# Transformer blocks with sparse, memory and latent attention, convolution and gated recurrence

A Trainium2 kernel in Tile, and a series of changes to it. Each change is traced through the code, then its result is given.

Most fp32 matmul operands are split into a rounded part and a remainder, and `mm3` sums three matmul products of such pairs into a PSUM bank. Working tiles come from pools whose tags are slots: `new` and `free` pass tags through the lists `free2` and `free8`, `load` rotates weights through three "wh" and three "wl" slots, and PSUM tags "mm", "S", "T" and "o" have three, two, two and one bank. In `block1` the generators `values` and `blocks` are stepped in turn, so that their matmuls interleave. The recurrence works by doubling levels: `hgrn_level` packs keys of even blocks with queries of odd blocks, `hgrn_heads` multiplies them into the weights `aa`, and decay factors in `fs` scale them for the next level. Semaphores, slot releases and waits are derived from the order in which the code accesses each tile.

## The inputs

The reference program's inputs, by name, type and shape:

~~~text
x: float32 [1, 512, 1024]
w_in: float32 [1, 1024, 6192]
conv_w: float32 [1, 3, 512]
w_conv_out: float32 [1, 512, 1024]
cmp_pos_k: float32 [1, 32, 64]
cmp_w1_k: float32 [1, 2048, 256]
cmp_w2_k: float32 [1, 256, 64]
cmp_pos_v: float32 [1, 32, 64]
cmp_w1_v: float32 [1, 2048, 256]
cmp_w2_v: float32 [1, 256, 64]
w_attn_out: float32 [1, 1024, 1024]
w_o: float32 [1, 1024, 1024]
g_mix: float32 [1, 1024]
g_ffn: float32 [1, 1024]
w_gate: float32 [1, 1024, 2816]
w_up: float32 [1, 1024, 2816]
w_down: float32 [1, 2816, 1024]
g_final: float32 [1024]
mem_2: float32 [1, 256, 1024]
positions_2: int32 [1, 512]
norm_mix_2: float32 [1, 1024]
norm_mem_2: float32 [1, 1024]
w_in_2: float32 [1, 1024, 3264]
q_a_norm_2: float32 [1, 384]
w_uq_2: float32 [1, 384, 768]
kv_a_norm_2: float32 [1, 256]
w_ukv_2: float32 [1, 256, 1024]
mla_q_norm_2: float32 [1, 192]
mla_k_norm_2: float32 [1, 192]
hg_lb_logits_2: float32 [2, 512]
hg_out_norm_2: float32 [1, 512]
w_mem_kv_2: float32 [1, 1024, 1024]
mem_q_norm_2: float32 [1, 128]
mem_k_norm_2: float32 [1, 128]
mla_out_norm_2: float32 [1, 512]
mem_out_norm_2: float32 [1, 512]
w_out_2: float32 [1, 1536, 1024]
norm_ffn_2: float32 [1, 1024]
w_gate_2: float32 [1, 1024, 2816]
w_up_2: float32 [1, 1024, 2816]
w_down_2: float32 [1, 2816, 1024]
~~~

## The kernel

This version passes the check below. Parts that the changes do not touch are left out, as marked.

~~~python
import itertools
import math
from contextlib import ExitStack
import numpy as np
import concourse.bass as bass
import concourse.tile as tile
from concourse import mybir
F32 = mybir.dt.float32
F32R = mybir.dt.float32r
U8 = mybir.dt.uint8
I32 = mybir.dt.int32
AF = mybir.ActivationFunctionType
ALU = mybir.AluOpType
AX = mybir.AxisListType
PSUM = bass.MemoryType.PSUM
P = 128
S = 512
NT = S // P
D = 1024
KD = D // P
FF = 2816
NF = FF // P
EARLY = 3
FILL = [1, 0, 0, 0, 0, 0, 0, 1, 0, 0, 0, 1, 2, 2, 2, 2]
PLAIN = ((0, "g"), (0, "u"), (1, "g"), (1, "u"), (2, "g"), (3, "g"))
EPS = 1e-6
NEG = -1e30
GUARD = 1e29
LEVELS = (1, 2, 4, 8, 16, 32, 64)
MASKED = LEVELS[:5]
SHIFT = 1.5 * 2.0**23
def cut12(x):
    out = []
    for _ in range(3):
        e = 2.0 ** (math.floor(math.log2(x)) - 11)
        out.append(math.floor(x / e) * e)
        x -= out[-1]
    return out + [x]
class Stream:
    def __init__(self):
        self.unit, self.at, self.size = {}, {}, 0
    def add(self, name, a):
        self.unit[name] = a.reshape(P, -1)
    def lin(self, name, w, kts=None):
        k = w.shape[0] // P
        t = w.reshape(k, P, w.shape[1]).transpose(1, 0, 2)
        self.add(name, t if kts is None else t[:, kts])
    def quarters(self, name, w):
        k = w.shape[0] // P
        t = w.reshape(2, k // 2, P, 2, P).transpose(2, 3, 0, 1, 4)
        self.add(name, np.stack([t[:, i, j] for i, j in ((0, 1), (0, 0), (1, 0), (1, 1))], 1))
    def place(self, name):
        n = self.unit[name].shape[1]
        self.at[name] = self.size
        self.size += P * n
        return self.at[name], n
    def total(self):
        return sum(a.size for a in self.unit.values())
    def array(self):
        assert len(self.at) == len(self.unit)
        return np.concatenate([np.ascontiguousarray(self.unit[n]).reshape(-1) for n in self.at])
class Consts:
    def __init__(self):
        self.parts, self.at, self.n = [], {}, 0
    def add(self, name, a):
        a = np.ascontiguousarray(a, np.float32)
        self.at[name] = (self.n, a.shape[1])
        self.parts.append(a)
        self.n += a.shape[1]
    def vec(self, name, v):
        self.add(name, v.reshape(-1, P).T)
    def array(self):
        return np.ascontiguousarray(np.concatenate(self.parts, 1))
def layout(i):
# ... lines 75 to 112 left out
    def ffn(n, wg, wu, wd):
        for t, m in ((t, m) for t in range(NF) for m in "gu"):
            w = wg if m == "g" else wu
            if (t, m) in PLAIN:
                ws.lin(f"{n}{m}{t}", w[:, t * P : t * P + P])
            elif t % 2 == 0:
                ws.quarters(f"{n}{m}{t}", w[:, t * P : t * P + 2 * P])
        for t in range(8):
            for h, k in enumerate((slice(0, 8), slice(8, 16), slice(16, 22))):
                ws.lin(f"{n}d{t}{h}", wd[:, t * P : t * P + P], k)
# ... lines 123 to 140 left out
    for half in range(2):
        for m in range(2):
            ws.lin(f"mv{half}{m}", wmem[:, 512 + 256 * half : 768 + 256 * half], slice(4 * m, 4 * m + 4))
    for half in range(2):
        ws.lin(f"uq{half}", j["w_uq"][0][:, 384 * half : 384 * half + 384])
# ... lines 146 to 166 left out
    cs.vec("conv_w", i["conv_w"][0])
    for c in "kv":
        p = i["cmp_pos_" + c][0].reshape(2, 16, 64).transpose(0, 2, 1).reshape(P, 16)
        cs.add("pos_" + c, p)
    cs.add("ident", np.eye(P))
    t = np.arange(P)
    cs.add("causal", np.concatenate([np.zeros((P, 384)), np.where(t[None] <= t[:, None], 0, NEG)], 1))
    tt, n = np.arange(S).reshape(NT, P).T, np.arange(32)
    cs.add("cmpneg", np.where(n * 16 + 31 <= tt[:, :, None], 0, -NEG).reshape(P, NT * 32))
    def tiles(a):
        return a.T.reshape(-1, P, a.shape[0])
    arrays = {
        "cs": cs.array(),
        "masks": np.concatenate(
            [t[None] // m == (t[:, None] // m) ^ 1 for m in MASKED]
            + [t[None] < t[:, None], t[None] > t[:, None]], 1
        ).astype(np.float32),
        "pos": np.ascontiguousarray(j["positions"].reshape(NT, P).T),
        "mt": np.ascontiguousarray(tiles(j["mem"][0])),
        "xt": np.ascontiguousarray(tiles(i["x"][0])),
    }
    return arrays, ws, cs.at
class Ring:
    def __init__(self, k, n):
        self.k, self.at = k, 0
        self.slots = [k.free2.pop(0) for _ in range(n)]
    def new(self, n, shape=(P, S), dt=F32):
        self.at += 1
        tag = self.slots[self.at % len(self.slots)]
        return self.k.sp.tile(list(shape), dt, tag=tag, name=self.k.name(n))
    def close(self):
        self.k.free2 += self.slots
class Kernel:
    def __init__(self, ctx, tc, d, ws, cat):
        self.tc, self.nc, self.d, self.ws = tc, tc.nc, d, ws
        self.n = 0
        self.wl_engine = tc.nc.vector
        self.side = ("T", 2)
        self.banks = 0
        e = ctx.enter_context
        self.cp = e(tc.tile_pool(name="const", bufs=1))
        self.wp = e(tc.tile_pool(name="weights", bufs=1))
        self.sp = e(tc.tile_pool(name="slots", bufs=1))
        self.pp = e(tc.tile_pool(name="psum", bufs=1, space=PSUM))
# ... lines 211 to 215 left out
        self.cst = self.cp.tile([P, ncs], F32, name="cst")
        self.cat = cat
        self.c = {k: self.cst[:, a : a + n] for k, (a, n) in cat.items()}
        self.ident = self.c["ident"]
        self.zero = self.cp.tile([P, 1], F32, name="zero")
        nc.gpsimd.memset(self.zero, 0.0)
        self.halfpi = self.cp.tile([P, 1], F32, name="halfpi")
        nc.vector.memset(self.halfpi, math.pi / 2)
        self.ones = self.cp.tile([P, 1], F32, name="ones")
        nc.vector.memset(self.ones, 1.0)
    def pair_masks(self):
        nc = self.nc
        n = len(MASKED) + 2
        self.masks = self.cp.tile([P, n * P], U8, name="masks")
        for j in range(2):
            w = n * P // 2
            t = self.new("masks")
            nc.scalar.dma_start(t[:, :w], self.d["masks"][:, j * w : j * w + w])
            nc.gpsimd.tensor_copy(self.masks[:, j * w : j * w + w], t[:, :w])
            self.free(t)
    def name(self, n):
        self.n += 1
        return f"{n}_{self.n}"
    def new(self, n, shape=(P, S), dt=F32, big=False):
        tag = (self.free8 if big else self.free2).pop(0)
        n = self.name(n)
        t = self.sp.tile(list(shape), dt, tag=tag, name=n)
        self.tags[id(t)] = (tag, big, t)
        return t
    def free(self, *ts):
        for t in ts:
            tag, big, _ = self.tags.pop(id(t))
            (self.free8 if big else self.free2).append(tag)
    def ring(self, n):
        return Ring(self, n)
    def misc(self, n, shape=(P, S), dt=F32):
        return self.rm.new(n, shape, dt)
    def new8(self, n, dt=F32):
        return self.new(n, (P, 4, S), dt, True)
    def ps(self, tag, bufs, shape=(P, S)):
        return self.pp.tile(list(shape), F32, tag=tag, bufs=bufs, name=self.name(tag))
    def small(self, n, w, bufs=1, dt=F32):
        n1 = self.name(n)
        return self.cp.tile([P, w], dt, tag=n1 if bufs == 1 else f"{n}{w}", bufs=bufs, name=n1)
    def load(self, name, *dims):
        nc = self.nc
        off, n = self.ws.place(name)
        raw = self.wp.tile([P, n], F32, tag="raw", bufs=2, name=self.name("raw"))
        nc.sync.dma_start(raw, self.d["ws"][off : off + P * n].rearrange("(p n) -> p n", p=P))
        wh = self.wp.tile([P, n], F32R, tag="wh", bufs=3, name=self.name("wh"))
        wl = self.wp.tile([P, n], F32R, tag="wl", bufs=3, name=self.name("wl"))
        nc.scalar.copy(wh, raw)
        if self.wl_engine is nc.gpsimd:
            nc.scalar.activation(wl, wh.bitcast(F32), AF.Copy, scale=-1.0)
            nc.gpsimd.dma_start(wl, raw, accum_op=ALU.add)
        else:
            nc.vector.tensor_sub(wl, raw, wh.bitcast(F32))
        k = n // dims[-1]
        return tuple(w.rearrange("p (k c) -> p k c", k=k) for w in (wh, wl))
    def mm3(self, out, a, b, first=True, last=True):
        mm = self.nc.tensor.matmul
        mm(out, a[0], b[0], start=first, stop=False)
        mm(out, a[0], b[1], start=False, stop=False)
        mm(out, a[1], b[0], start=False, stop=last)
    def lin(self, w, x, out=None, first=True, last=True, k0=0):
        if out is None:
            out = self.ps("mm", 3)
        k = w[0].shape[1]
        for j in range(k):
            self.mm3(out, (w[0][:, j], w[1][:, j]), x[k0 + j], first and j == 0, last and j == k - 1)
        return out
    def split(self, h, l, src):
        self.nc.scalar.copy(h, src)
        self.nc.vector.tensor_sub(l, src, h.bitcast(F32))
    def split_gain(self, h, l, src, g):
        self.nc.scalar.activation(h, src, AF.Copy, scale=g)
        self.nc.vector.scalar_tensor_tensor(l, src, g, h.bitcast(F32), op0=ALU.mult, op1=ALU.subtract)
    def parts(self, raw):
        q, n = raw.shape[1:]
        w = [self.wp.tile([P, q * n], F32R, tag=t, bufs=3, name=self.name(t)) for t in ("wh", "wl")]
        w = [a.rearrange("p (q n) -> p q n", q=q) for a in w]
        self.split(*w, raw)
        return [[a[:, j].rearrange("p (k c) -> p k c", c=P) for a in w] for j in range(q)]
    def product(self, out, w, x, part, first=True, last=True):
        for k, (h, l) in enumerate(x):
            self.mm3(
                out, [a[:, k] for a in w], (h[:, part], l[:, part]), first and k == 0, last and k == len(x) - 1
            )
    def halves(self, src, rb, gain, out, done=None):
        nc = self.nc
        W = S // 2
# ... lines 307 to 330 left out
    def quarters(self, name):
# ... lines 332 to 335 left out
        c, d = (self.wp.tile([P, j, S], F32, tag="raw", bufs=2, name=self.name("d")) for j in (2, 1))
# ... lines 337 to 346 left out
    def winograd(self, w, x, out):
        nc = self.nc
        W = S // 2
# ... lines 350 to 371 left out
    def bank(self):
        self.banks += 1
        ps = self.ps(*(("mm", 3), ("S", 2), ("mm", 3), ("S", 2), ("mm", 3), ("o", 1))[self.banks % 6])
        return ps.rearrange("p (a b) -> p a b", a=2)
    def operand(self, n, k, big=True):
        hold, out = [], []
        for j in range(0, k, 4):
            m = min(4, k - j)
            if big and m == 4 and len(self.free8) > 1:
                h, l = self.new8(n + "h", F32R), self.new8(n + "l", F32R)
                hold += [h, l]
                out += [(h[:, i], l[:, i]) for i in range(4)]
            else:
                t = [(self.new(n + "h", dt=F32R), self.new(n + "l", dt=F32R)) for _ in range(m)]
                out += t
                hold += [a for b in t for a in b]
        return out, hold
    def square_sum(self, acc, src, first, scale=1.0, last=False):
        nc = self.nc
        w = src.shape[1]
        if first:
            nc.scalar.activation(acc, src, AF.Square, scale=scale)
        else:
            t = self.new("sq")
            nc.scalar.activation(t[:, :w], src, AF.Square, scale=scale)
            (nc.vector if last else nc.gpsimd).tensor_add(acc, acc, t[:, :w])
            self.free(t)
    def sums(self, accs):
        out = self.ps(*self.side, (P, sum(a.shape[1] for a in accs) // P))
        t = 0
        for acc in accs:
            self.sum_into(out[:, t : t + acc.shape[1] // P], acc)
            t += acc.shape[1] // P
        return out
    def sum_into(self, out, acc):
        for t in range(out.shape[1]):
            self.nc.tensor.matmul(out[:, t : t + 1], acc[:, t * P : t * P + P], self.ones, start=True, stop=True)
    def rstd(self, sums, dim, pre=None, post=1.0):
        nc = self.nc
        n = int(np.prod(sums.shape[1:]))
        shape = list(sums.shape)
        def make(bufs=6, dt=F32):
            t = self.small("rs", n, bufs, dt)
            return t if len(shape) == 2 else t.rearrange("p (a b) -> p a b", b=shape[2])
        v, t, g = make(), make(), make(1, I32)
        if pre is None:
            nc.vector.tensor_scalar(v, sums, 1.0 / dim, EPS, op0=ALU.mult, op1=ALU.add)
        else:
            nc.vector.tensor_mul(t, pre, pre)
            nc.vector.scalar_tensor_tensor(v, sums, 1.0 / dim, t, op0=ALU.mult, op1=ALU.mult)
# ... lines 422 to 431 left out
    def bcast(self, r):
        n = r.shape[1]
        ps = self.ps(*self.side)
        for t in range(n):
            self.nc.tensor.transpose(ps[:, t * P : t * P + P], r[:, t : t + 1].to_broadcast([P, P]), self.ident)
        rb = self.new("rb")
        self.nc.scalar.copy(rb[:, : n * P], ps[:, : n * P])
        return rb
    def start(self):
        nc, c = self.nc, self.c
        idle = self.new("idle", dt=mybir.dt.bfloat16)
        nc.vector.memset(idle, 0.0)
        ps = self.ps("mm", 3)
        for j in range(13):
            nc.tensor.matmul(ps, idle[:, :P], idle, start=True, stop=True)
        self.free(idle)
        n, nhold = self.operand("n", KD)
        out = [self.ps("S", 2), self.ps("S", 2), self.ps("o", 1)]
        acc = self.new("acc")
        small = self.cat["ident"][0]
        for k in range(KD):
            x = self.new("x")
            nc.sync.dma_start(x, self.d["xt"][k])
            if k == 0:
                nc.sync.dma_start(self.cst[:, :small], self.d["cs"][:, :small])
            wh, wl = self.load(f"first{k}", P)
            self.split_gain(*n[k], x, c["g_mix"][:, k : k + 1])
            for j, o in enumerate(out):
                self.mm3(o, (wh[:, j], wl[:, j]), n[k], k == 0, k == KD - 1)
            if k == 0:
                nc.scalar.activation(acc, x, AF.Square)
            else:
                q = self.new("sq")
                nc.scalar.activation(q, x, AF.Square)
                nc.vector.tensor_add(acc, acc, q)
                self.free(q)
            self.free(x)
        nc.sync.dma_start(self.cst[:, small:], self.d["cs"][:, small:])
        rt = self.rstd(self.sums([acc]), D)
        self.free(acc)
        return n, nhold, rt, self.bcast(rt), out
    def block1(self):
# ... lines 474 to 476 left out
        gbr = self.cp.tile([P, NT, 3, 16], F32, name="gbr")
        V, blocks = [], {}
        values = self.values(n, rt, gbr, V)
        blk = self.blocks(n, rb, first, blocks)
        for step in [values] * 4 + [blk, values, blk, blk, values, values, blk, values]:
            next(step, None)
        bc32 = [self.new("bc") for _ in range(4)]
        fill = self.conv(n, rb, bc32)
# ... lines 485 to 535 left out
        def source(k):
            x = self.new("x")
            nc.sync.dma_start(x, self.d["xt"][k])
            return x
# ... lines 540 to 560 left out
        mix, mhold = self.operand("mix", 4)
        a = self.operand("mix", 4, False)
        mix, mhold = mix + a[0], mhold + a[1]
        for t in range(0, KD, 2):
# ... lines 565 to 575 left out
        for a in n:
            self.free(*a)
        n, nhold = self.operand("n2", KD, False)
        h = [self.new8("h1"), self.new8("h1")]
        acc = self.new("acc")
        early = [self.load(f"wo{t}", P) for t in range(EARLY)]
        early = [(w, self.lin([a[:, : KD - 2] for a in w], mix, last=False)) for w in early]
        early = [self.lin([a[:, KD - 2 :] for a in w], mix, ps, False, k0=KD - 2) for w, ps in early]
        for t in range(KD):
            x = self.new("x")
            nc.scalar.dma_start(x, self.d["xt"][t])
            ps = early[t] if t < EARLY else self.lin(self.load(f"wo{t}", P), mix)
            ht = h[t // 4][:, t % 4]
            nc.vector.tensor_add(ht, ps, x)
            self.split_gain(*n[t], ht, c["g_ffn"][:, t : t + 1])
            self.square_sum(acc, ht, t == 0, last=t == KD - 1)
            self.free(x)
        self.free(*mhold)
        return h, n, nhold, acc
    def values(self, n, rt, gbr, V):
        nc = self.nc
        gbrf = gbr.rearrange("p t b h -> p t (b h)")
        for br in range(2):
            vt = self.new8(f"v{br}", F32R)
            V.append(vt)
            banks = []
            for t, half in itertools.product(range(NT), range(2)):
                t, half = (2 * t + half) % NT, t // 2
                if t == 0:
                    self.wl_engine = nc.gpsimd
                    u = self.load(f"v{br}{half}", 280)
                    self.wl_engine = nc.vector
                if half == 0:
                    banks.append(self.ps("T", 2) if t == NT - 1 else self.ps("mm", 3))
                ps = banks[t]
                for k in range(4 * half, 4 * half + 4):
                    nh, nl = (a[:, t * P : t * P + P] for a in n[k])
                    self.mm3(ps[:, :280], (nh, nl), [a[:, k % 4] for a in u], k == 0, k == KD - 1)
                if half == 0:
                    if t % 2:
                        yield
                    continue
                sc = rt[:, t : t + 1]
                v = vt[:, t].rearrange("p (h c) -> p h c", h=4)
                pv = ps[:, :256].rearrange("p (h c) -> p h c", h=4)
                nc.scalar.activation(v[:, :, :64], pv, AF.Copy, scale=sc)
                nc.vector.scalar_tensor_tensor(
                    v[:, :, 64:], pv, sc, v[:, :, :64].bitcast(F32), op0=ALU.mult, op1=ALU.subtract
                )
                nc.scalar.activation(gbrf[:, t, 24 * br : 24 * br + 24], ps[:, 256:280], AF.Sigmoid, scale=sc)
                if t % 2:
                    yield
    def keys_steps(self, g, n, rb):
        nc = self.nc
        kg, qg = self.new8("kg", F32R), self.new8("qg", F32R)
        sides = ((slice(0, 64), slice(64, P)), (slice(64, P), slice(0, 64)))
        ps = self.lin(self.load(f"kk{g}", P), n)
        k32 = self.misc("k32")
        nc.vector.tensor_mul(k32, ps, rb)
        for b, (me, other) in enumerate(sides):
            kh, kl = kg[:, 2 * b], kg[:, 2 * b + 1]
            nc.scalar.copy(kh[me], k32[me])
            nc.vector.tensor_copy(kh[other], kh[me].bitcast(F32))
            nc.vector.tensor_sub(kl[me], k32[me], kh[me].bitcast(F32))
            nc.vector.tensor_copy(kl[other], kl[me].bitcast(F32))
        yield None
        for j in range(2):
            ps = self.lin(self.load(f"q{2 * g + j}", P), n)
            q32 = self.misc("q32")
            nc.vector.scalar_tensor_tensor(q32, ps, 0.125, rb, op0=ALU.mult, op1=ALU.mult)
            for s, (me, other) in enumerate(sides):
                q = qg[:, 2 * j + s]
                nc.scalar.copy(q[me], q32[me])
                nc.vector.tensor_sub(q[other], q32[me], q[me].bitcast(F32))
            if j == 0:
                yield None
        yield kg, qg
    def conv(self, n, rb, out):
        nc, cw = self.nc, self.c["conv_w"]
        for t in range(4):
            w = [cw[:, 4 * j + t : 4 * j + t + 1] for j in range(3)]
            ps = self.lin(self.load(f"cc{t}", P), n)
            y = out[t]
            nc.vector.tensor_mul(y, ps, rb)
            yield
            ps = self.lin(self.load(f"ch{t}", P), n)
            u = self.misc("u")
            nc.vector.tensor_mul(u, ps, y)
# ... lines 664 to 673 left out
    def nsa_cmp(self, g, qg, kc, kcz, gbr):
# ... lines 675 to 688 left out
        for t in range(NT):
            nc.tensor.transpose(ps[:, t].rearrange("p h n -> p (h n)"), st[:, t * P : t * P + P], self.ident)
        pc = self.misc("pc", (P, NT, 4, 32))
        pr, sr = (a.rearrange("p t h n -> p (t h) n") for a in (pc, ps))
        neg = self.c["cmpneg"].rearrange("p (t n) -> p t n", t=NT).unsqueeze(2).to_broadcast([P, NT, 4, 32])
        nm, sm = self.small("nm", 16, 2), self.small("csm", 16, 2)
        wide = lambda x: x.unsqueeze(2).to_broadcast([P, 16, 32])
        nc.vector.tensor_sub(pc, neg, ps)
        nc.vector.tensor_reduce(nm, pr, op=ALU.min, axis=AX.X)
# ... lines 698 to 707 left out
        for t in range(NT):
            nc.tensor.transpose(
                tp[:, t * P : t * P + P], pc[:, t].rearrange("p h n -> p (h n)"), self.ident
            )
        ch, cl = self.rc.new("ch", dt=F32R), self.rc.new("cl", dt=F32R)
        self.split(ch, cl, tp)
        return None, ch, cl
    def nsa_soft(self, h, q, kg, gbr):
        nc = self.nc
        sm = self.small("sm", 8, 8)
        smv = sm.rearrange("p (t b) -> p t b", b=2)
        hold = [self.rp.new("P") for _ in range(5)]
        pt = [
            [hold[1 + 3 * b][:, 384:], hold[2][:, 256 * b : 256 * b + 256], hold[1 + 3 * b][:, :384], hold[3 * b]]
            for b in range(2)
        ]
        for i in range(NT):
            w = P * (i + 1)
            qs = q[:, i * P : i * P + P]
            n = 2 if w <= S // 2 else 1
            kv = kg.rearrange("p (b j) s -> p b j s", b=2)
            for b in range(2):
                if b % n == 0:
                    both = self.ps("S", 2)[:, : n * w].rearrange("p (b w) -> p b w", b=n)
                    for j in range(2):
                        nc.tensor.matmul(both, qs, kv[:, b : b + n, j, :w], start=j == 0, stop=j == 1)
                ps = both[:, b % n]
                pi = pt[b][i]
                m = self.small("m", 1, 8)
                nc.vector.tensor_tensor_reduce(
                    pi, ps, self.c["causal"][:, S - w :], scale=-1.0, scalar=3e38,
                    op0=ALU.add, op1=ALU.min, accum_out=m,
                )
                nc.scalar.activation(pi, pi, AF.Exp, bias=m, scale=-1.0, accum_out=smv[:, i, b : b + 1])
        nc.vector.reciprocal(sm, sm)
        nc.vector.tensor_mul(smv, smv, gbr[:, :, 1:, h])
# ... lines 744 to 748 left out
    def nsa_out(self, h, pt, pc, vc, V, o32):
        nc = self.nc
        kv = h // 4
        po = self.ps(*(("mm", 3) if h % 2 else ("o", 1)))
        cv = vc[h % 4][:, kv * P : kv * P + P]
        for j, x in enumerate(pc[1:]):
            nc.tensor.matmul(po, cv, x, start=j == 0, stop=False)
        banks = [[(0, 0)], [(0, 1), (0, 3)], [(0, 2), (1, 2)], [(1, 0)], [(1, 1), (1, 3)]]
        for bank in banks:
            tp = self.ps("T", 2)
            at, todo = 0, []
            for b, j in bank:
                todo.append((b, j, at))
                for i in range(j, NT):
                    nc.tensor.transpose(tp[:, at : at + P], pt[b][i][:, j * P : j * P + P], self.ident)
                    at += P
            th, tl = self.rt.new("th", dt=F32R), self.rt.new("tl", dt=F32R)
            self.split(th[:, :at], tl[:, :at], tp[:, :at])
            for b, j, a in todo:
                w = S - j * P
                v = V[b][:, j, kv * P : kv * P + P]
                last = (b, j) == banks[-1][-1]
                nc.tensor.matmul(po[:, j * P :], v, th[:, a : a + w], start=False, stop=False)
                nc.tensor.matmul(po[:, j * P :], v, tl[:, a : a + w], start=False, stop=last)
        me, other = (slice(0, 64), slice(64, P)) if h % 2 == 0 else (slice(64, P), slice(0, 64))
        t = self.misc("t")
        nc.scalar.copy(t[me], po[other])
        nc.vector.tensor_add(o32[h // 8][me, (h // 2) % 4], po[me], t[me])
    def blocks(self, n, rb, first, out):
        nc = self.nc
        for ck in "kv":
            B, Bh, Bl = self.new8("B"), self.new8("Bh", F32R), self.new8("Bl", F32R)
            Bv = B.rearrange("p a b -> p (a b)").rearrange("p (l h n) -> p l h n", l=16, h=4)
            Bu = Bv.rearrange("p l h n -> p h n l")
            nc.gpsimd.memset(Bv[64:, :, :, 31:32], 0.0)
            for t in range(2):
                ps = first.pop(0) if first else self.lin(self.load(f"c{ck}{t}", P), n)
                y = self.new("kv")
                nc.vector.tensor_mul(y, ps, rb)
                for s in range(2):
                    yv = y[64 * s : 64 * s + 64].rearrange("p (n l) -> p n l", l=16)
                    nc.scalar.copy(Bu[:64, 2 * t + s], yv)
                    nc.scalar.copy(Bu[64:, 2 * t + s, :31], yv[:, 1:])
                self.free(y)
                Bp = B.rearrange("p a b -> p (a b)").rearrange("p (l m) -> p l m", l=16)[:, :, 64 * t : 64 * t + 64]
                nc.gpsimd.tensor_add(Bp, Bp, self.c["pos_" + ck].unsqueeze(2).to_broadcast([P, 16, 64]))
            yield
            self.split(Bh, Bl, B)
            self.free(B)
            out[ck] = (Bh, Bl)
            yield
    def compress(self, blocks):
        nc = self.nc
        hid = {}
        for ck in "kv":
            ps = self.ps("mm", 3)
            for t in range(4):
                w = self.load(f"w1{ck}{t}", 256)
                for l in range(4):
                    x = [b[:, t, l * P : l * P + P] for b in blocks[ck]]
                    self.mm3(ps[:, :256], x, [a[:, l] for a in w], t == 0 and l == 0, t == 3 and l == 3)
                if t == 1:
                    yield
            self.free(*blocks[ck])
            g = self.new("gelu")
            nc.scalar.activation(g[:, :256], ps[:, :256], AF.Gelu_apprx_tanh)
            tp = self.ps("T", 2)
            for j in range(2):
                nc.tensor.transpose(tp[:, j * P : j * P + P], g[:, j * P : j * P + P], self.ident)
            self.free(g)
            if ck == "k":
                x = self.new("hid", (P, 2, 256), F32R)
                self.split(x[:, 0], x[:, 1], tp[:, :256])
                hid[ck] = [x]
                yield
        hid["v"] = []
        for j in range(2):
            x, xl = (self.new("hid", dt=F32R) for _ in range(2))
            src = tp[:, j * P : j * P + P].rearrange("p (g n) -> p g n", g=4).unsqueeze(2)
            v, lv = (a.rearrange("p (g r n) -> p g r n", g=4, r=4) for a in (x, xl))
            self.split(v, lv, src.to_broadcast([P, 4, 4, 32]))
            hid["v"] += [x, xl]
        kc, vc = yield
        w2 = self.load("w2", 192)
        ps = self.ps("mm", 3)
        for j in range(2):
            x = [hid["k"][0][:, a, j * P : j * P + P] for a in range(2)]
# ... lines 836 to 854 left out
        def split(ops):
            for t, o in enumerate(ops, len(act)):
                self.split(*o, u[t])
                self.free(u[t])
            act.extend(ops)
# ... lines 860 to 927 left out
    def tables(self):
        nc, c = self.nc, self.c
        pi = self.cp.tile([P, NT], I32, name="posi")
# ... lines 931 to 939 left out
        def whole(out, x, scale):
            nc.vector.tensor_scalar(y, x, scale, SHIFT, op0=ALU.mult, op1=ALU.add)
            nc.vector.tensor_scalar(out, y, SHIFT, None, op0=ALU.subtract)
# ... lines 943 to 973 left out
    def rotate(self, out, x, one, two, tmp):
        nc = self.nc
        n = x.shape[1]
        t1, t2 = (tmp[:, j * 256 : j * 256 + n * 64].rearrange("p (n f) -> p n f", n=n) for j in range(2))
        nc.vector.tensor_mul(t1, x, one)
        nc.vector.tensor_mul(t2[:, :, :32], x[:, :, 32:], two[:, :, :32])
        nc.vector.tensor_mul(t2[:, :, 32:], x[:, :, :32], two[:, :, 32:])
        d = out.shape[2]
        t1, t2 = (t.unsqueeze(2).to_broadcast([P, n, d, 64]) for t in (t1, t2))
        nc.vector.tensor_add(out, t1, t2)
    def hgrn(self, n, rb, rt, fill):
# ... lines 985 to 993 left out
        lbk = self.cp.tile([P, 8], F32, name="lbk")
# ... lines 995 to 999 left out
        for half in range(2):
            u = [self.load(f"hi{half}{m}", 288) for m in range(2)]
            for t in range(NT):
                ps = self.ps("mm", 3)
                for k in range(KD):
                    x = [a[:, t * P : t * P + P] for a in n[k]]
                    self.mm3(ps[:, :288], x, [a[:, k % 4] for a in u[k // 4]], k == 0, k == KD - 1)
                o = slice(256 * half, 256 * half + 256)
                self.split_gain(vh[:, t, o], vl[:, t, o], ps[:, :256], rt[:, t : t + 1])
                nc.vector.tensor_copy(kr[:, t, 32 * half : 32 * half + 32], ps[:, 256:288])
        self.rw2 = self.ring(8)
        fs, zs = self.new8("f"), [self.new8("z") for _ in range(2)]
        z = [zs[h // 2][:, 2 * (h % 2) : 2 * (h % 2) + 2] for h in range(4)]
        aa = self.new8("a")
        ds = []
        def diagonal(h):
            dc = self.small("dc", NT, 4)
            nc.vector.tensor_copy(dc, self.sums([ds[h]]))
            self.free(ds[h])
            nc.vector.tensor_mul(
                aa[:, h].rearrange("p (t c) -> p t c", t=NT),
                self.ident.unsqueeze(1).to_broadcast([P, NT, P]),
                dc.unsqueeze(2).to_broadcast([P, NT, P]),
            )
        sc = 128**-0.5
        for h in range(4):
            f = fs[:, h]
            ps = self.lin(self.load(f"hf{h}", P), n)
            nc.vector.tensor_mul(f, ps, rb)
            nc.scalar.activation(f, f, AF.Sigmoid)
            nc.vector.tensor_scalar(f, f, lbk[:, 4 + h : 5 + h], lbk[:, h : h + 1], op0=ALU.mult, op1=ALU.add)
            nc.gpsimd.tensor_scalar(z[h][:, 0], f, -sc, sc, op0=ALU.mult, op1=ALU.add)
        for h in range(4):
            ps = self.lin(self.load(f"hq{h}", P), n)
            q = self.new("q")
            nc.vector.tensor_mul(q, ps, rb)
            nc.scalar.activation(q, q, AF.Silu)
            d = self.new("d")
            nc.gpsimd.tensor_mul(d, q, z[h][:, 0])
            for j in range(2):
                o, r = (slice(S // 2 * i, S // 2 * i + S // 2) for i in (j, 1 - j))
                nc.vector.tensor_mul(z[h][:, 1, r], q[:, o], fs[:, h, o])
            self.free(q)
            ds.append(d)
            if h:
                diagonal(h - 1)
        next(fill)
        diagonal(3)
        return krs, vh, vl, zs, fs, z, aa
    def hgrn_level(self, m, h, z, fs, last=False):
        nc = self.nc
        nb = S // (2 * m)
        step = S + m * (nb > 1)
        v = bass.AP(tensor=z[h].tensor, offset=z[h].offset, ap=[list(z[h].ap[0]), [2 * m, nb], [step, 2], [1, m]])
        wh, wl = self.rw2.new("Wh", dt=F32R), self.rw2.new("Wl", dt=F32R)
        self.split(*(w.rearrange("p (b two m) -> p b two m", two=2, m=m) for w in (wh, wl)), v)
        if not last:
            t = fs[:, h].rearrange("p (b two m) -> p b two m", two=2, m=m)[:, :, :, 0]
            a, b = slice(0, nb // 2), slice(nb // 2, nb)
            nc.vector.tensor_mul(v[:, :, 0], v[:, :, 0], t[:, :, 1:].to_broadcast([P, nb, m]))
            for o, r in ((a, b), (b, a)):
                nc.gpsimd.tensor_mul(v[:, o, 1], v[:, o, 1], t[:, r, :1].to_broadcast([P, nb // 2, m]))
            nc.gpsimd.tensor_mul(t[:, :, 0], t[:, :, 0], t[:, :, 1])
        return wh, wl
    def hgrn_heads(self, vh, vl, fs, z, aa, fill):
        nc = self.nc
        for li, m in enumerate(LEVELS):
            if m in MASKED:
                mask = self.masks[:, li * P : li * P + P].unsqueeze(1).to_broadcast([P, 2, P])
            w = [self.hgrn_level(m, h, z, fs) for h in range(4)]
            if m > 1:
                next(fill)
                self.wl_engine = nc.gpsimd
            for h, (wh, wl) in enumerate(w):
                ps = self.ps(*(("S", 2), ("S", 2), ("o", 1), ("T", 2))[h])
                pv, av = (a.rearrange("p (t c) -> p t c", t=NT)[:, :2] for a in (ps, aa[:, h]))
                for j in range(2):
                    x, y = ([w[:, o : o + P] for w in (wh, wl)] for o in (j * P, j * P + 2 * P))
                    self.mm3(pv[:, j], x, y)
                if m in MASKED:
                    nc.vector.copy_predicated(av, mask, pv)
                else:
                    for o in range(0, P, 2 * m):
                        for r, cc in ((o, o + m), (o + m, o)):
                            r, cc = slice(r, r + m), slice(cc, cc + m)
                            nc.scalar.copy(av[r, :, cc], pv[r, :, cc])
        below, above = (
            self.masks[:, j * P : j * P + P].unsqueeze(1).to_broadcast([P, 2, P])
            for j in (len(MASKED), len(MASKED) + 1)
        )
        for h in range(4):
            av = aa[:, h].rearrange("p (t c) -> p t c", t=NT)
            ps = self.ps("o", 1)[:, : 2 * P].rearrange("p (t c) -> p t c", t=2)
            for j in range(2):
                nc.tensor.transpose(ps[:, j], av[:, j], self.ident)
            nc.vector.copy_predicated(av[:, 2:], above, ps)
            nc.vector.copy_predicated(av[:, :2], below, self.zero.unsqueeze(2).to_broadcast([P, 2, P]))
        for h in range(4):
            x, y = self.ps("T", 2), self.ps("T", 2)
            for m in (128, 256):
                wh, wl = self.hgrn_level(m, h, z, fs, m == 256)
                if m == 128:
                    jobs = [(x[:, 0:128], 0, 384, 512), (y[:, 256:384], 256, 128, 256)]
                else:
                    jobs = [(x[:, 128:384], 0, 256, 512), (y[:, 0:256], 128, 256, 512)]
                for o, s, t0, t1 in jobs:
                    self.mm3(o, (wh[:, s : s + P], wl[:, s : s + P]), (wh[:, t0:t1], wl[:, t0:t1]))
            parts = []
            for src in (aa[:, h], x[:, :384], y[:, :384]):
                ah, al = self.rw2.new("ah", dt=F32R), self.rw2.new("al", dt=F32R)
                w = src.shape[1]
                self.split(ah[:, :w], al[:, :w], src)
                parts.append((ah, al))
            po = self.ps("o", 1)
            v = lambda j: [a[:, j, h * P : h * P + P] for a in (vh, vl)]
            for t in range(NT):
                o = slice(t * P, t * P + P)
                self.mm3(po[:, o], v(t), [a[:, o] for a in parts[0]], t == 0, False)
            for n, (p, at, t0, w, j) in enumerate([(1, 0, 128, 384, 0), (2, 0, 256, 256, 1), (2, 256, 384, 128, 2)]):
                self.mm3(po[:, t0 : t0 + w], v(j), [a[:, at : at + w] for a in parts[p]], False, n == 2)
            nc.scalar.copy(z[h][:, 1], po)
        self.rw2.close()
    def mem_operand(self):
        nc, c = self.nc, self.c
        W = 256
# ... lines 1125 to 1134 left out
    def mem_kv(self, ops, hold, r, rb, kk, vv):
        nc, c = self.nc, self.c
        W = 256
# ... lines 1138 to 1193 left out
    def mem_out(self, h, pt, vv):
        nc = self.nc
        po = self.ps("o", 1)
        for j in range(2):
            tp = self.ps("T", 2)
            for t in range(NT):
                a = 256 * (t % 2) + j * P
                nc.tensor.transpose(tp[:, t * P : t * P + P], pt[t // 2][:, a : a + P], self.ident)
            th, tl = self.rt.new("th", dt=F32R), self.rt.new("tl", dt=F32R)
            self.split(th, tl, tp)
            self.mm3(po, [a[:, h * P : h * P + P] for a in vv[j]], (th, tl), j == 0, j == 1)
        return po
# ... lines 1206 to 1286 left out
    def mla_turn(self, h, qn, qp, kn, kp, gain):
        nc = self.nc
        def turned(x):
            tp = self.ps("T", 2)
            for t in range(NT):
                nc.tensor.transpose(tp[:, t * P : t * P + P], x[:, t, h * P : h * P + P], self.ident)
            return tp, self.rq.new("xh", dt=F32R)
# ... lines 1294 to 1303 left out
        return kh, kl, kph, kpl, qh, ql, qs
    def mla_soft(self, h, kh, kl, kph, kpl, qh, ql, qs, fq):
        nc = self.nc
        mm = nc.tensor.matmul
# ... lines 1308 to 1350 left out
    def attended(self, po, y, gain, acc, h):
        self.split_gain(*y, po, gain[:, h : h + 1])
        self.square_sum(acc, po, h == 0, last=h == 3)
    def outs(self, name, y, done):
        for t in range(0, KD, 2):
            w = self.load(f"{name}{t}", 2 * P)
            ps = [self.lin([a[:, :, j * P : j * P + P] for a in w], y) for j in range(2)]
            for j in range(2):
                done(t + j, ps[j])
            yield
# ... lines 1361 to 1444 left out
        def scaled(rb, engine=nc.gpsimd):
            def done(t, ps):
                o, xt = self.new("o"), x[t // 4][:, t % 4]
                nc.vector.tensor_mul(o, ps, rb[0])
                engine.tensor_add(xt, xt, o)
                self.free(o)
            return done
        def plain(t, ps):
            xt = x[t // 4][:, t % 4]
            nc.vector.tensor_add(xt, ps, xt)
# ... lines 1455 to 1523 left out
        def finish(t, ps):
            scaled(rbl, nc.vector)(t, ps)
            xt = x[t // 4][:, t % 4]
            self.split_gain(*n[t], xt, c["norm_ffn"][:, t : t + 1])
            self.square_sum(acc, xt, t == 0, last=t == KD - 1)
# ... lines 1529 to 1531 left out
        def done(t, ps):
            xt = x[t // 4][:, t % 4]
            nc.vector.tensor_add(xt, ps, xt)
            nc.sync.dma_start(self.d["out"][t], xt)
        self.ffn("f2", x, c["norm_ffn"], n, nhold, acc, done)
    def run(self):
# ... lines 1538 to 1540 left out
        gain = self.cp.tile([P, KD], F32, name="gain12")
# ... lines 1542 to 1570 left out
        def final():
            for t in range(KD):
                ht = h[t // 4][:, t % 4]
                nc.vector.scalar_tensor_tensor(ht, ht, c["g_final"][:, t : t + 1], rb, op0=ALU.mult, op1=ALU.mult)
            self.free(rb)
        self.block2(h, n2, n2hold, rt, mkv, memkv, final)
def program(tc, d, ws, cat):
    with ExitStack() as ctx:
        Kernel(ctx, tc, d, ws, cat).run()
def kernel(**inputs):
# ... lines 1581 to 1585 left out
    for n, a in arrays.items():
        feed[f"in_{n}_dram"] = a
        d[n] = nc.dram_tensor(f"in_{n}_dram", a.shape, mybir.dt.from_np(a.dtype), kind="ExternalInput").ap()
    d["ws"] = nc.dram_tensor("in_ws_dram", (ws.total(),), F32, kind="ExternalInput").ap()
    d["out"] = nc.dram_tensor("out_0_dram", (KD, P, S), F32, kind="ExternalOutput").ap()
# ... lines 1591 to 1596 left out
~~~

## The check

Each version is built for the chip and then run in the instruction-level simulator with its race detector on. The run must end, and the outputs must be finite and agree with the reference within bounds. A version can fail by a data race (a PSUM bank conflict among them), a semaphore race, a deadlock, NaN or inf, wrong values, a read of memory that it has not written, or a refusal by the build. The simulator fills memory that was never written with NaN and refuses most reads of bytes that still belong to an earlier tile. Tile gives a tile its slot at its first write; tiles of one tag take their slots in the order in which the code first writes them, while other ready work may be reordered; a deadlock over slots is found when the kernel is built.

## Change 1, to the kernel above

This one passes the check and is taken as given; some later changes start from it.

~~~diff
--- before.py
+++ after.py
@@ -439,12 +439,6 @@
         return rb
     def start(self):
         nc, c = self.nc, self.c
-        idle = self.new("idle", dt=mybir.dt.bfloat16)
-        nc.vector.memset(idle, 0.0)
-        ps = self.ps("mm", 3)
-        for j in range(13):
-            nc.tensor.matmul(ps, idle[:, :P], idle, start=True, stop=True)
-        self.free(idle)
         n, nhold = self.operand("n", KD)
         out = [self.ps("S", 2), self.ps("S", 2), self.ps("o", 1)]
         acc = self.new("acc")
~~~

## Change 2, on top of change 1

~~~diff
--- before.py
+++ after.py
@@ -590,25 +590,15 @@
         nc = self.nc
         gbrf = gbr.rearrange("p t b h -> p t (b h)")
         for br in range(2):
+            u = [self.load(f"v{br}{h}", 280) for h in range(2)]
             vt = self.new8(f"v{br}", F32R)
             V.append(vt)
-            banks = []
-            for t, half in itertools.product(range(NT), range(2)):
-                t, half = (2 * t + half) % NT, t // 2
-                if t == 0:
-                    self.wl_engine = nc.gpsimd
-                    u = self.load(f"v{br}{half}", 280)
-                    self.wl_engine = nc.vector
-                if half == 0:
-                    banks.append(self.ps("T", 2) if t == NT - 1 else self.ps("mm", 3))
-                ps = banks[t]
-                for k in range(4 * half, 4 * half + 4):
+            for t in range(NT):
+                ps = self.ps("mm", 3)
+                for k in range(KD):
                     nh, nl = (a[:, t * P : t * P + P] for a in n[k])
-                    self.mm3(ps[:, :280], (nh, nl), [a[:, k % 4] for a in u], k == 0, k == KD - 1)
-                if half == 0:
-                    if t % 2:
-                        yield
-                    continue
+                    w = [a[:, k % 4] for a in u[k // 4]]
+                    self.mm3(ps[:, :280], (nh, nl), w, k == 0, k == KD - 1)
                 sc = rt[:, t : t + 1]
                 v = vt[:, t].rearrange("p (h c) -> p h c", h=4)
                 pv = ps[:, :256].rearrange("p (h c) -> p h c", h=4)
@@ -617,8 +607,7 @@
                     v[:, :, 64:], pv, sc, v[:, :, :64].bitcast(F32), op0=ALU.mult, op1=ALU.subtract
                 )
                 nc.scalar.activation(gbrf[:, t, 24 * br : 24 * br + 24], ps[:, 256:280], AF.Sigmoid, scale=sc)
-                if t % 2:
-                    yield
+                yield
     def keys_steps(self, g, n, rb):
         nc = self.nc
         kg, qg = self.new8("kg", F32R), self.new8("qg", F32R)
@@ -718,14 +707,10 @@
         for i in range(NT):
             w = P * (i + 1)
             qs = q[:, i * P : i * P + P]
-            n = 2 if w <= S // 2 else 1
-            kv = kg.rearrange("p (b j) s -> p b j s", b=2)
             for b in range(2):
-                if b % n == 0:
-                    both = self.ps("S", 2)[:, : n * w].rearrange("p (b w) -> p b w", b=n)
-                    for j in range(2):
-                        nc.tensor.matmul(both, qs, kv[:, b : b + n, j, :w], start=j == 0, stop=j == 1)
-                ps = both[:, b % n]
+                ps = self.ps("S", 2)[:, :w]
+                nc.tensor.matmul(ps, qs, kg[:, 2 * b, :w], start=True, stop=False)
+                nc.tensor.matmul(ps, qs, kg[:, 2 * b + 1, :w], start=False, stop=True)
                 pi = pt[b][i]
                 m = self.small("m", 1, 8)
                 nc.vector.tensor_tensor_reduce(
@@ -777,15 +762,14 @@
             nc.gpsimd.memset(Bv[64:, :, :, 31:32], 0.0)
             for t in range(2):
                 ps = first.pop(0) if first else self.lin(self.load(f"c{ck}{t}", P), n)
-                y = self.new("kv")
-                nc.vector.tensor_mul(y, ps, rb)
                 for s in range(2):
-                    yv = y[64 * s : 64 * s + 64].rearrange("p (n l) -> p n l", l=16)
-                    nc.scalar.copy(Bu[:64, 2 * t + s], yv)
-                    nc.scalar.copy(Bu[64:, 2 * t + s, :31], yv[:, 1:])
-                self.free(y)
-                Bp = B.rearrange("p a b -> p (a b)").rearrange("p (l m) -> p l m", l=16)[:, :, 64 * t : 64 * t + 64]
-                nc.gpsimd.tensor_add(Bp, Bp, self.c["pos_" + ck].unsqueeze(2).to_broadcast([P, 16, 64]))
+                    r = slice(64 * s, 64 * s + 64)
+                    pv = ps[r].rearrange("p (n l) -> p n l", l=16)
+                    rv = rb[r].rearrange("p (n l) -> p n l", l=16)
+                    nc.vector.tensor_mul(Bu[:64, 2 * t + s], pv, rv)
+                    nc.vector.tensor_mul(Bu[64:, 2 * t + s, :31], pv[:, 1:], rv[:, 1:])
+            Bp = B.rearrange("p a b -> p (a b)").rearrange("p (l m) -> p l m", l=16)
+            nc.gpsimd.tensor_add(Bp, Bp, self.c["pos_" + ck].unsqueeze(2).to_broadcast([P, 16, P]))
             yield
             self.split(Bh, Bl, B)
             self.free(B)
@@ -1074,26 +1058,14 @@
                     nc.vector.copy_predicated(av, mask, pv)
                 else:
                     for o in range(0, P, 2 * m):
-                        for r, cc in ((o, o + m), (o + m, o)):
-                            r, cc = slice(r, r + m), slice(cc, cc + m)
-                            nc.scalar.copy(av[r, :, cc], pv[r, :, cc])
-        below, above = (
-            self.masks[:, j * P : j * P + P].unsqueeze(1).to_broadcast([P, 2, P])
-            for j in (len(MASKED), len(MASKED) + 1)
-        )
-        for h in range(4):
-            av = aa[:, h].rearrange("p (t c) -> p t c", t=NT)
-            ps = self.ps("o", 1)[:, : 2 * P].rearrange("p (t c) -> p t c", t=2)
-            for j in range(2):
-                nc.tensor.transpose(ps[:, j], av[:, j], self.ident)
-            nc.vector.copy_predicated(av[:, 2:], above, ps)
-            nc.vector.copy_predicated(av[:, :2], below, self.zero.unsqueeze(2).to_broadcast([P, 2, P]))
+                        r, cc = slice(o, o + m), slice(o + m, o + 2 * m)
+                        nc.scalar.copy(av[r, :, cc], pv[r, :, cc])
         for h in range(4):
             x, y = self.ps("T", 2), self.ps("T", 2)
             for m in (128, 256):
                 wh, wl = self.hgrn_level(m, h, z, fs, m == 256)
                 if m == 128:
-                    jobs = [(x[:, 0:128], 0, 384, 512), (y[:, 256:384], 256, 128, 256)]
+                    jobs = [(x[:, 0:128], 0, 128, 256), (y[:, 256:384], 256, 384, 512)]
                 else:
                     jobs = [(x[:, 128:384], 0, 256, 512), (y[:, 0:256], 128, 256, 512)]
                 for o, s, t0, t1 in jobs:
~~~

The change loads both weight halves up front in `values`, issues one score product per branch in `nsa_soft`, writes `B` straight from PSUM, and in `hgrn_heads` drops the transposed fold and alters the `m == 128` jobs. Two things are to be checked: whether `aa` receives each diagonal block's weights in its own place, and whether the job slices match the query order in `z[h][:, 1]`.

`hgrn` stores the query halves exchanged: column c of `z[h][:, 1]` holds position (c + 256) mod 512. `mm3(pv[:, j], x, y)` multiplies columns from `j * P` of `wh` by columns from `j * P + 2 * P`. Above the diagonal this pairs keys and queries of tile j; below it, query rows of tile j + 2 meet key columns of tile j + 2. `av` covers tiles 0 and 1 only. The `^ 1` masks still copy both triangles for m up to 16, while for 32 and 64 only the upper one is copied. The transposes that carried the lower triangles to `av[:, 2:]` are gone. Tiles 2 and 3 keep only their diagonal, and tiles 0 and 1 weight later keys into earlier queries.

At `m == 128`, `wh[:, 128:256]` holds queries 384 to 511 and `wh[:, 384:512]` holds queries 128 to 255. The new jobs multiply key tile 0 by query tile 3 and key tile 2 by query tile 1, yet `po` adds them as tiles 1 and 3. The loss in `aa` comes first, since levels 1 to 64 run before these jobs.

Verdict: it gives wrong values.

Result: the version gave wrong values.

~~~text
output 0 (1, 512, 1024): relative error 4.066e-01 (under 2e-2 is asked for); farthest at (0, 337, 564): 17.8400821685791 for -15.406773567199707
~~~

## Change 3, on top of change 1

~~~diff
--- before.py
+++ after.py
@@ -590,25 +590,15 @@
         nc = self.nc
         gbrf = gbr.rearrange("p t b h -> p t (b h)")
         for br in range(2):
+            u = [self.load(f"v{br}{h}", 280) for h in range(2)]
             vt = self.new8(f"v{br}", F32R)
             V.append(vt)
-            banks = []
-            for t, half in itertools.product(range(NT), range(2)):
-                t, half = (2 * t + half) % NT, t // 2
-                if t == 0:
-                    self.wl_engine = nc.gpsimd
-                    u = self.load(f"v{br}{half}", 280)
-                    self.wl_engine = nc.vector
-                if half == 0:
-                    banks.append(self.ps("T", 2) if t == NT - 1 else self.ps("mm", 3))
-                ps = banks[t]
-                for k in range(4 * half, 4 * half + 4):
+            for t in range(NT):
+                ps = self.ps("mm", 3)
+                for k in range(KD):
                     nh, nl = (a[:, t * P : t * P + P] for a in n[k])
-                    self.mm3(ps[:, :280], (nh, nl), [a[:, k % 4] for a in u], k == 0, k == KD - 1)
-                if half == 0:
-                    if t % 2:
-                        yield
-                    continue
+                    w = [a[:, k % 4] for a in u[k // 4]]
+                    self.mm3(ps[:, :280], (nh, nl), w, k == 0, k == KD - 1)
                 sc = rt[:, t : t + 1]
                 v = vt[:, t].rearrange("p (h c) -> p h c", h=4)
                 pv = ps[:, :256].rearrange("p (h c) -> p h c", h=4)
@@ -617,8 +607,7 @@
                     v[:, :, 64:], pv, sc, v[:, :, :64].bitcast(F32), op0=ALU.mult, op1=ALU.subtract
                 )
                 nc.scalar.activation(gbrf[:, t, 24 * br : 24 * br + 24], ps[:, 256:280], AF.Sigmoid, scale=sc)
-                if t % 2:
-                    yield
+                yield
     def keys_steps(self, g, n, rb):
         nc = self.nc
         kg, qg = self.new8("kg", F32R), self.new8("qg", F32R)
@@ -718,14 +707,10 @@
         for i in range(NT):
             w = P * (i + 1)
             qs = q[:, i * P : i * P + P]
-            n = 2 if w <= S // 2 else 1
-            kv = kg.rearrange("p (b j) s -> p b j s", b=2)
             for b in range(2):
-                if b % n == 0:
-                    both = self.ps("S", 2)[:, : n * w].rearrange("p (b w) -> p b w", b=n)
-                    for j in range(2):
-                        nc.tensor.matmul(both, qs, kv[:, b : b + n, j, :w], start=j == 0, stop=j == 1)
-                ps = both[:, b % n]
+                ps = self.ps("S", 2)[:, :w]
+                nc.tensor.matmul(ps, qs, kg[:, 2 * b, :w], start=True, stop=False)
+                nc.tensor.matmul(ps, qs, kg[:, 2 * b + 1, :w], start=False, stop=True)
                 pi = pt[b][i]
                 m = self.small("m", 1, 8)
                 nc.vector.tensor_tensor_reduce(
@@ -777,15 +762,14 @@
             nc.gpsimd.memset(Bv[64:, :, :, 31:32], 0.0)
             for t in range(2):
                 ps = first.pop(0) if first else self.lin(self.load(f"c{ck}{t}", P), n)
-                y = self.new("kv")
-                nc.vector.tensor_mul(y, ps, rb)
                 for s in range(2):
-                    yv = y[64 * s : 64 * s + 64].rearrange("p (n l) -> p n l", l=16)
-                    nc.scalar.copy(Bu[:64, 2 * t + s], yv)
-                    nc.scalar.copy(Bu[64:, 2 * t + s, :31], yv[:, 1:])
-                self.free(y)
-                Bp = B.rearrange("p a b -> p (a b)").rearrange("p (l m) -> p l m", l=16)[:, :, 64 * t : 64 * t + 64]
-                nc.gpsimd.tensor_add(Bp, Bp, self.c["pos_" + ck].unsqueeze(2).to_broadcast([P, 16, 64]))
+                    r = slice(64 * s, 64 * s + 64)
+                    pv = ps[r].rearrange("p (n l) -> p n l", l=16)
+                    rv = rb[r].rearrange("p (n l) -> p n l", l=16)
+                    nc.vector.tensor_mul(Bu[:64, 2 * t + s], pv, rv)
+                    nc.vector.tensor_mul(Bu[64:, 2 * t + s, :31], pv[:, 1:], rv[:, 1:])
+            Bp = B.rearrange("p a b -> p (a b)").rearrange("p (l m) -> p l m", l=16)
+            nc.gpsimd.tensor_add(Bp, Bp, self.c["pos_" + ck].unsqueeze(2).to_broadcast([P, 16, P]))
             yield
             self.split(Bh, Bl, B)
             self.free(B)
~~~

The change loads both weight halves before the tile loop in `values`, gives each branch its own score bank in `nsa_soft`, and builds `B` by multiplying PSUM with `rb` directly in `blocks`. Two things are to be checked: whether the three "wh" and "wl" slots suffice while `u` is held across yields, and whether `B` is fully written and each position added exactly once before `split`.

`u` holds two of the three slots of "wh" and of "wl". Four `values` steps of `block1` do the four tiles of branch 0, and the last reads of its pair precede the fourth yield. The fifth step loads the second pair. The `blk` steps in between load, once `first` is empty, through `self.lin(self.load(f"c{ck}{t}", P), n)`, one weight at a time and read in full before the next load, so the third slot serves them. Each load's `raw` tile is read only inside `load`. Each tile's `ps` is evacuated before its yield, and eight yields meet eight `values` steps.

For each of four heads `2 * t + s`, `Bu[:64, 2 * t + s]` receives 32 x 16 products, and `Bu[64:, 2 * t + s, :31]` receives 31 x 16. The memset on `Bv[64:, :, :, 31:32]` supplies the remaining column, so all 2048 entries of every partition are written. Each product has one PSUM input, `pv`, and one SBUF input, `rv`. The `tensor_add` stands after the loop over `t` and covers [P, 16, 128], 2048 entries, once. `split` reads `B` after it, a dependency on the same tile. In `nsa_soft` each branch still sums planes 2b and 2b + 1 of `kg`, in an "S" tile of its own that one `tensor_tensor_reduce` reads before the tag's second next tile needs the slot.

Verdict: it passes the check.

Result: the version passed the check.

## Change 4, on top of change 3

~~~diff
--- before.py
+++ after.py
@@ -1009,15 +1009,12 @@
             nc.gpsimd.tensor_scalar(z[h][:, 0], f, -sc, sc, op0=ALU.mult, op1=ALU.add)
         for h in range(4):
             ps = self.lin(self.load(f"hq{h}", P), n)
-            q = self.new("q")
+            q = z[h][:, 1]
             nc.vector.tensor_mul(q, ps, rb)
             nc.scalar.activation(q, q, AF.Silu)
             d = self.new("d")
             nc.gpsimd.tensor_mul(d, q, z[h][:, 0])
-            for j in range(2):
-                o, r = (slice(S // 2 * i, S // 2 * i + S // 2) for i in (j, 1 - j))
-                nc.vector.tensor_mul(z[h][:, 1, r], q[:, o], fs[:, h, o])
-            self.free(q)
+            nc.vector.tensor_mul(q, q, fs[:, h])
             ds.append(d)
             if h:
                 diagonal(h - 1)
~~~

The change computes the query directly in `z[h][:, 1]` and multiplies it there by `fs[:, h]`, in place of a separate `q` tile and two half-width products. Two things are to be checked: whether `z[h][:, 1]` holds its columns in the order that `hgrn_level` and `hgrn_heads` read, and whether `d` is formed from `q` before the in-place product overwrites it.

The version it starts from wrote `z[h][:, 1, r]` from `q[:, o]` with the halves exchanged; now column c of `z[h][:, 1]` holds position c. The readers are unaltered. In `hgrn_heads`, `y` starts at `j * P + 2 * P`, so key rows of tile j now meet queries of tile j + 2, and the products land in `av` as weights inside tile j. In `hgrn_level`, the pairs `(a, b), (b, a)` scale queries of pair i by the factor of pair i + nb/2. At m = 256, `nb` is 1 and `step` is `S`, so `v` takes columns 0 to 255, the queries of positions 0 to 255, where the jobs count on 256 to 511. At m = 128, `(x[:, 0:128], 0, 384, 512)` takes query tile 3 for tile 1.

For `d`, `nc.gpsimd.tensor_mul(d, q, z[h][:, 0])` precedes `nc.vector.tensor_mul(q, q, fs[:, h])` in the code. Both name the same bytes, so the write waits for the read and the diagonal stays right. Every weight off the diagonal is formed from the wrong query.

Verdict: it gives wrong values.

Result: the version gave wrong values.

~~~text
output 0 (1, 512, 1024): relative error 1.268e-01 (under 2e-2 is asked for); farthest at (0, 137, 785): -9.934396743774414 for -24.95290756225586
~~~

## Change 5, on top of change 3

~~~diff
--- before.py
+++ after.py
@@ -439,6 +439,12 @@
         return rb
     def start(self):
         nc, c = self.nc, self.c
+        idle = self.new("idle", dt=mybir.dt.bfloat16)
+        nc.vector.memset(idle, 0.0)
+        ps = self.ps("mm", 3)
+        for j in range(13):
+            nc.tensor.matmul(ps, idle[:, :P], idle, start=True, stop=True)
+        self.free(idle)
         n, nhold = self.operand("n", KD)
         out = [self.ps("S", 2), self.ps("S", 2), self.ps("o", 1)]
         acc = self.new("acc")
~~~

The change puts back at the head of `start` an `idle` tile, its memset to zero and thirteen matmuls on it into an "mm" bank that nothing reads. Two things are to be checked: whether the tag that `idle` returns to `free2` can pass to its next tile once the matmuls have read it, and whether the extra "mm" tile is released for the later tiles of that tag.

`idle` takes the front tag of `free2`, and `self.free(idle)` appends it behind every other free tag. The memset writes the whole tile, so the matmuls read zeros and no unwritten byte. The next tile on that tag is first written further on in the code. Its slot depends on the accessors of `idle` alone, one memset and thirteen matmuls. The matmuls wait for the memset and for a bank, and none of the fourteen waits on a later line, so the release comes.

The "mm" tile is 512 fp32 columns, one 2 KiB bank, and takes one of three slots. Its only accessors are the thirteen matmuls, each with `start=True, stop=True`. The Trainium skill, in "TensorE: Matmul & The Clock Gate", states that matmuls start and complete in program order, so the thirteenth ends the tile's use; no reader has to follow. The eight rounds of `start` accumulate in two "S" banks and one "o" bank. Later users such as `lin` and `values` open their "mm" tile with `start=True`, which overwrites, so these zeros enter no sum.

Verdict: it passes the check.

Result: the version passed the check.

## Change 6, to the kernel above

~~~diff
--- before.py
+++ after.py
@@ -724,14 +724,10 @@
         for i in range(NT):
             w = P * (i + 1)
             qs = q[:, i * P : i * P + P]
-            n = 2 if w <= S // 2 else 1
-            kv = kg.rearrange("p (b j) s -> p b j s", b=2)
             for b in range(2):
-                if b % n == 0:
-                    both = self.ps("S", 2)[:, : n * w].rearrange("p (b w) -> p b w", b=n)
-                    for j in range(2):
-                        nc.tensor.matmul(both, qs, kv[:, b : b + n, j, :w], start=j == 0, stop=j == 1)
-                ps = both[:, b % n]
+                ps = self.ps("S", 2)[:, :w]
+                nc.tensor.matmul(ps, qs, kg[:, 2 * b, :w], start=True, stop=False)
+                nc.tensor.matmul(ps, qs, kg[:, 2 * b + 1, :w], start=False, stop=True)
                 pi = pt[b][i]
                 m = self.small("m", 1, 8)
                 nc.vector.tensor_tensor_reduce(
~~~

The change makes `nsa_soft` compute each branch's scores in its own "S" tile with two matmuls, where narrow widths formerly computed both branches together. Two things are to be checked: whether `kg[:, 2 * b]` and `kg[:, 2 * b + 1]` are the planes that `kv` selected for branch `b`, and whether each "S" tile is released by its reader before the two-slot tag needs it again.

`keys_steps` fills `kg` with `kh, kl = kg[:, 2 * b], kg[:, 2 * b + 1]`. The removed view `kv` split the same axis as `(b j)` with two branches, so `kv[:, b, j]` was plane 2b + j. The new matmuls take plane 2b with `start=True, stop=False` and plane 2b + 1 with `start=False, stop=True`, both against `qs` and both over `:w`. Each branch thus sums the same two products over the same columns, and `ps` is a [P, w] tile of at most 512 fp32 columns, one bank.

The loop has widths 128, 256, 384 and 512 and now draws an "S" tile for each of two branches, eight per head on two slots. The accessors of one tile are its two matmuls and one `tensor_tensor_reduce`, which writes `pi` and `m`; the `Exp` activation reads `pi`, not `ps`. A third tile therefore waits for the reduce of the first, which stands earlier in the code and needs nothing from later "S" tiles. No tile stays held across branches, so two slots carry the loop.

Verdict: it passes the check.

Result: the version passed the check.

## Change 7, on top of change 3

~~~diff
--- before.py
+++ after.py
@@ -607,7 +607,8 @@
                     v[:, :, 64:], pv, sc, v[:, :, :64].bitcast(F32), op0=ALU.mult, op1=ALU.subtract
                 )
                 nc.scalar.activation(gbrf[:, t, 24 * br : 24 * br + 24], ps[:, 256:280], AF.Sigmoid, scale=sc)
-                yield
+                if t % 2:
+                    yield
     def keys_steps(self, g, n, rb):
         nc = self.nc
         kg, qg = self.new8("kg", F32R), self.new8("qg", F32R)
~~~

The change makes `values` yield after every second tile rather than every tile, so that each of its first four calls from `block1` does two tiles. Two things are to be checked: whether the step list in `block1` still runs `values` to its end and tolerates calls after that, and whether the earlier loads and `new8` tiles of the second branch leave `blk` the slots it needs.

With `if t % 2`, `values` yields after t = 1 and t = 3 of each branch, four yields in all. `block1` steps through `[values] * 4` first, so the fourth call ends at the yield after t = 3 of branch 1, with all eight tiles done. Nothing but the end of the loops follows. The four later `values` entries go through `next(step, None)`, which returns `None` on a finished generator. `blk` still gets four steps for its four yields.

In the third call the loads of branch 1 find one free "wh" and "wl" slot and one freed by branch 0, whose last reads at t = 3 stand earlier. When `blk` first runs, both pairs have had their last read, so its single loads meet no held pair. Of the big tags, `v0` and `v1` are two; `B`, `Bh`, `Bl` for "k" make five; `self.free(B)` leaves four; the three for "v" make seven. In the version it starts from `v1` came after the first three, and the count also went 5, 4, 7. So `free8` is never drawn deeper.

Verdict: it passes the check.

Result: the version passed the check.

## Change 8, on top of change 3

~~~diff
--- before.py
+++ after.py
@@ -1027,16 +1027,13 @@
     def hgrn_level(self, m, h, z, fs, last=False):
         nc = self.nc
         nb = S // (2 * m)
-        step = S + m * (nb > 1)
-        v = bass.AP(tensor=z[h].tensor, offset=z[h].offset, ap=[list(z[h].ap[0]), [2 * m, nb], [step, 2], [1, m]])
+        v = bass.AP(tensor=z[h].tensor, offset=z[h].offset, ap=[list(z[h].ap[0]), [2 * m, nb], [S + m, 2], [1, m]])
         wh, wl = self.rw2.new("Wh", dt=F32R), self.rw2.new("Wl", dt=F32R)
         self.split(*(w.rearrange("p (b two m) -> p b two m", two=2, m=m) for w in (wh, wl)), v)
         if not last:
             t = fs[:, h].rearrange("p (b two m) -> p b two m", two=2, m=m)[:, :, :, 0]
-            a, b = slice(0, nb // 2), slice(nb // 2, nb)
-            nc.vector.tensor_mul(v[:, :, 0], v[:, :, 0], t[:, :, 1:].to_broadcast([P, nb, m]))
-            for o, r in ((a, b), (b, a)):
-                nc.gpsimd.tensor_mul(v[:, o, 1], v[:, o, 1], t[:, r, :1].to_broadcast([P, nb // 2, m]))
+            for j, e in enumerate((nc.vector, nc.gpsimd)):
+                e.tensor_mul(v[:, :, j], v[:, :, j], t[:, :, 1 - j : 2 - j].to_broadcast([P, nb, m]))
             nc.gpsimd.tensor_mul(t[:, :, 0], t[:, :, 0], t[:, :, 1])
         return wh, wl
     def hgrn_heads(self, vh, vl, fs, z, aa, fill):
~~~

The change makes `hgrn_level` use the step `S + m` at every level and scale queries with one product on `nc.gpsimd`, using each block's own factor. Two things are to be checked: whether `v` addresses the intended query columns of `z[h][:, 1]` when `nb` is 1, and whether each query block in `v[:, :, 1]` is multiplied by the factor in `t` belonging to its sequence positions.

`hgrn` still stores query halves exchanged, so column c of `z[h][:, 1]` holds position (c + 256) mod 512. At m = 256, `nb` is 1, and the step `S + m` sets `v[:, 0, 1]` to query columns 256 to 511, which hold positions 0 to 255. The jobs `(x[:, 128:384], 0, 256, 512)` and `(y[:, 0:256], 128, 256, 512)` multiply key tiles 0 and 1 by these, and `po` adds the results at columns 256 to 511. Every position of the second half gets its weights on the first half from a query 256 places earlier.

At smaller m, `v[:, b, 1]` holds queries of pair (b + nb/2) mod nb. The new `e.tensor_mul` scales it by `t[:, b, 0]`, the factor of pair b. At m = 1, column 3 holds position 259 and is scaled by the factor of position 2 instead of 258. This fault is met first: it runs from level 1 on and already enters the level 2 products, while the step matters only at m = 256. Both leave finite but wrong weights.

Verdict: it gives wrong values.

Result: the version gave wrong values.

~~~text
output 0 (1, 512, 1024): relative error 2.300e-02 (under 2e-2 is asked for); farthest at (0, 257, 479): 18.12172508239746 for 26.219173431396484
~~~
